# A change to a kernel

A Trainium2 kernel in raw Bass. Each change is traced through the code before it is run; then its result is given, and at the end why.

## The inputs

From the reference program:

~~~python
D_MODEL = 1024
BATCH = 1
SEQ = 1024
DEPTH = 1
GRID_W = 64
CTX_LEN = 256
EPS = 1e-6
NEG_INF = -1e30
ROPE_THETA = 10000.0
N_BRANCH = 3
BRANCH_WIDTH = 512
GDN_HEADS = 4
GDN_DK = 128
GDN_DV = 128
GDN_CHUNK = 64
GDN_CONV = 4
SWA_Q_HEADS = 8
SWA_KV_HEADS = 2
SWA_GROUP = SWA_Q_HEADS // SWA_KV_HEADS
SWA_HEAD_DIM = 64
SWA_WINDOW = 128
SWA_BLOCK = 128
LRU_WIDTH = 512
LRU_BLOCKS = 8
LRU_CONV = 4
LRU_C = 8.0
N_EXPERTS = 16
EXPERT_HIDDEN = 2048
EC_CAPACITY = 2
IN_SIZES = (GDN_HEADS * GDN_DK, GDN_HEADS * GDN_DK, GDN_HEADS * GDN_DV, GDN_HEADS * GDN_DV,
            2 * GDN_HEADS, 2 * GDN_HEADS,
            SWA_Q_HEADS * SWA_HEAD_DIM, SWA_KV_HEADS * SWA_HEAD_DIM, SWA_KV_HEADS * SWA_HEAD_DIM,
            LRU_WIDTH, LRU_WIDTH,
            N_BRANCH * D_MODEL)
IN_SPLITS = tuple(sum(IN_SIZES[:i + 1]) for i in range(len(IN_SIZES) - 1))
D_IN = sum(IN_SIZES)
kernel_name = 'hybrid_gdn_swa_rglru_ecmoe_prefix_dit'
F32 = jnp.float32
~~~

The reference program's inputs, by name, type and shape:

~~~text
x: float32 [1, 1024, 1024]
c: float32 [1, 1024]
ctx: float32 [1, 256, 1024]
c_ctx: float32 [1024]
w_ada: float32 [1, 1024, 6144]
b_ada: float32 [1, 6144]
norm1_g: float32 [1, 1024]
norm2_g: float32 [1, 1024]
w_in: float32 [1, 1024, 6928]
gdn_conv_w: float32 [1, 4, 1536]
gdn_a_log: float32 [1, 2, 4]
gdn_dt_bias: float32 [1, 2, 4]
gdn_onorm_g: float32 [1, 128]
swa_qnorm_g: float32 [1, 64]
swa_knorm_g: float32 [1, 64]
swa_sink: float32 [1, 8]
lru_conv_w: float32 [1, 4, 512]
lru_conv_b: float32 [1, 512]
lru_gate_w: float32 [1, 2, 2, 8, 64, 64]
lru_gate_b: float32 [1, 2, 2, 512]
lru_lambda: float32 [1, 2, 512]
w_branch: float32 [1, 3, 512, 1024]
w_out: float32 [1, 1024, 1024]
w_router: float32 [1, 1024, 16]
w_exp_gate: float32 [1, 16, 1024, 2048]
w_exp_up: float32 [1, 16, 1024, 2048]
w_exp_down: float32 [1, 16, 2048, 1024]
~~~

## The kernel

This version passes the check below. Parts that the changes do not touch are left out, as marked.

~~~python
from contextlib import ExitStack
import concourse.bass as bass
from concourse import mybir
from concourse.alu_op_type import AluOpType as ALU
# ... lines 5 to 10 stand in the diff
KD = D // P
SEQ, CTX = 1024, 256
CT, XT = CTX // P, SEQ // P
NT = CT + XT
TOK = CTX + SEQ
EPS = 1e-6
BIG = 1e30
GH, GC = 4, 64
W5 = 512
C5 = W5 // P
SH, SKV, HD = 8, 2, 64
NQK = SH + SKV
KEYS = 3 * P + CTX
NE, EH = 16, 2048
CAP = 2 * SEQ // NE
Q0, Z0, AB0, S0, XR0, Y0, G0 = 0, 1536, 2048, 2064, 2832, 3344, 3856
PCOL = dict(cc=KD * 2, b_ada=2 * KD, n1=KD, gconv=48, lconv=16, lconvb=4, lgb=16, lam=8, onorm=1)
PROW = dict(alog=8, dtb=8, qkg=NQK * HD, sink=SH)
PCON = dict(ident=P, ones=P, ident64=GC, blk=P, tri128=2 * P, tri=2 * GC, md=2 * GC, mdt=2 * GC, strict=2 * GC)
PSWA = dict(smask=3 * KEYS, cos=XT * 32, sin=XT * 32)
def offsets(widths):
    at, out = 0, {}
    for name, w in widths.items():
        out[name] = (at, at + w)
        at += w
    return out, at
PCOL_AT, PCOL_N = offsets(PCOL)
PROW_AT, PROW_N = offsets(PROW)
PCON_AT, PCON_N = offsets(PCON)
PSWA_AT, PSWA_N = offsets(PSWA)
class Core:
    def __init__(self, nc, io, ctx):
        self.nc, self.io, self.ctx = nc, io, ctx
        self.ps = ctx.enter_context(nc.psum_tensor("ps", [P, 8, 512], F32))
        self.col = self.keep("col_params", [P, PCOL_N])
        self.row = self.keep("row_params", [P, PROW_N])
        self.con = self.keep("tables", [P, PCON_N])
        self.mods = self.keep("mods", [P, 2 * KD, 2])
        self.silu_c = self.keep("silu_c", [P, KD, 2])
        self.scale1 = self.keep("scale1", [P, KD, 2])
        self.hT = None
    def keep(self, name, shape, dt=F32):
        return self.ctx.enter_context(self.nc.sbuf_tensor(name, shape, dt))
    def sem(self, name):
        self.sems.append(self.nc.alloc_semaphore(name=name))
        return self.sems[-1]
    def phase(self, build, *args):
        self.sems = []
        build(self, *args)
        self.nc.clear_and_free_semaphores(self.sems)
        self.nc.all_engine_barrier()
# ... lines 62 to 67 left out
    def k(self, name):
        a, b = PCON_AT[name]
        return self.con[:, a:b]
# ... lines 71 to 73 left out
def adaln(core):
    nc, io, ps = core.nc, core.io, core.ps
    NG, GW = 2 * D // 512, 512
    s_par, s_ld = core.sem("ada_params"), [core.sem(f"ada_w{i}") for i in range(NG)]
    s_silu, s_mm, s_row, s_col, s_ev, s_sc = (core.sem("ada_" + n) for n in (
        "silu", "multiplied", "rows_kept", "columns", "biased", "scale"))
    w_view = io["w_ada"].rearrange("(k p) n -> p k n", p=P)
    with ExitStack() as ctx:
        w = ctx.enter_context(nc.sbuf_tensor("w_ada_sb", [P, NG, KD, GW], F32))
        rows = ctx.enter_context(nc.sbuf_tensor("ada_rows", [2, NG, GW], F32))
# ... lines 84 to 86 left out
        def _(sp):
            sp.dma_start(core.col[:], io["col"]).then_inc(s_par, 16)
            for g in range(NG):
                sp.dma_start(w[:, g], w_view[:, :, g * GW:(g + 1) * GW]).then_inc(s_ld[g], 16)
            sp.dma_start(core.con[:], io["con"]).then_inc(s_par, 16)
            sp.dma_start(core.row[:], io["row"]).then_inc(s_par, 16)
        @block.scalar
        def _(act):
            act.wait_ge(s_par, 48)
            nc.scalar.activation(core.silu_c[:], cc, ACT.Silu).then_inc(s_silu, 1)
            for g in range(NG):
                act.wait_ge(s_mm, g + 1)
                nc.scalar.copy(rows[:, g, :], ps[0:2, g, :]).then_inc(s_row, 1)
        @block.tensor
        def _(pe):
            def columns(g):
                pe.wait_ge(s_row, g + 1)
                for n in range(GW // P):
                    at = 2 * (g * GW // P + n)
                    tr = nc.tensor.transpose(ps[:, NG, at:at + 2], rows[:, g, n * P:(n + 1) * P], core.k("ident")[0:2, 0:2])
                return tr
# ... lines 108 to 128 left out
def norm1(core):
    nc, io, ps = core.nc, core.io, core.ps
    hT = core.hT
# ... lines 132 to 135 left out
    H = KD // 2
    with ExitStack() as ctx:
# ... lines 138 to 141 left out
        ident = core.k("ident")
# ... lines 143 to 149 left out
        def _(sp):
            def body(i, _, peeled):
                for j in range(2):
                    if not peeled:
                        sp.wait_ge(s_xn, 2 * (i - 1) + j + 1)
                    sp.dma_start(x[:, j, :], x_view[2 * i + j]).then_inc(s_ld[j], 16)
            rounds(sp, body)
        @block.scalar
        def _(act):
            def body(i, x_tiles, peeled):
                for j in range(2):
                    t = 2 * i + j
                    act.wait_ge(s_ld[j], 16 * i + 16)
                    if not (peeled and j == 0):
                        act.wait_ge(s_rt, t)
                    nc.scalar.activation(junk[:], x[:, j, :], ACT.Square, accum_out=st[:, j, 0:1]).then_inc(s_sq, 1)
                    act.wait_ge(s_v, t + 1)
                    nc.scalar.activation(st[:, j, 2:3], st[:, j, 1:2], ACT.Sqrt).then_inc(s_rt, 1)
                for j in range(2):
                    t = 2 * i + j
                    act.wait_ge(s_tr, t + 1)
                    for k in range(H):
                        ev = nc.scalar.activation(
                            hT[:, k, bass.ts(t, P)], ps[:, 2 * j, k * P:(k + 1) * P], ACT.Identity,
                            scale=core.scale1[:, k, 1 - x_tiles:2 - x_tiles],
                            bias=shift1[:, k, 1 - x_tiles:2 - x_tiles])
                    ev.then_inc(s_ea, 1)
            rounds(act, body)
        @block.vector
        def _(dve):
            def body(i, x_tiles, peeled):
                for j in range(2):
                    t = 2 * i + j
                    dve.wait_ge(s_sq, t + 1)
                    nc.vector.tensor_scalar(st[:, j, 1:2], st[:, j, 0:1], 1.0 / D, EPS, ALU.mult, ALU.add).then_inc(s_v, 1)
                    dve.wait_ge(s_rt, t + 1)
                    nc.vector.reciprocal(st[:, j, 3:4], st[:, j, 2:3]).then_inc(s_r, 1)
                    dve.wait_ge(s_r, t + 1)
                    if not peeled:
                        dve.wait_ge(s_tr, 2 * (i - 1) + j + 1)
                    nc.vector.tensor_scalar(xn[:, j, :], x[:, j, :], st[:, j, 3:4], None, ALU.mult).then_inc(s_xn, 1)
                for j in range(2):
                    t = 2 * i + j
                    dve.wait_ge(s_tr, t + 1)
                    for k in range(H, KD):
                        ev = nc.vector.tensor_scalar(
                            hT[:, k, bass.ts(t, P)], ps[:, 2 * j + 1, (k - H) * P:(k - H + 1) * P],
                            core.scale1[:, k, 1 - x_tiles:2 - x_tiles], shift1[:, k, 1 - x_tiles:2 - x_tiles],
                            ALU.mult, ALU.add)
                    ev.then_inc(s_ed, 1)
            rounds(dve, body)
        @block.tensor
        def _(pe):
            def body(i, _, peeled):
                for j in range(2):
                    t = 2 * i + j
                    pe.wait_ge(s_xn, t + 1)
                    if not peeled:
                        pe.wait_ge(s_ea, 2 * (i - 1) + j + 1)
                        pe.wait_ge(s_ed, 2 * (i - 1) + j + 1)
                    for k in range(KD):
                        tr = nc.tensor.transpose(ps[:, 2 * j + k // H, (k % H) * P:(k % H + 1) * P],
                                                 xn[:, j, k * P:(k + 1) * P], ident)
                    tr.then_inc(s_tr, 1)
            rounds(pe, body)
class Serial:
    def __init__(self, eng, sem, base=0):
        self.eng, self.sem, self.base, self.n = eng, sem, base, 0
    def __call__(self, ins):
        ins.then_inc(self.sem, 1)
        self.n += 1
        self.eng.wait_ge(self.sem, self.base + self.n)
# ... lines 222 to 233 left out
def load_w_in(core, sp, dst, col, width, sem):
    sp.dma_start(dst, core.io["w_in"].rearrange("(k p) n -> p k n", p=P)[:, :, col:col + width]).then_inc(sem, 16)
PIECES = ((0, CTX, 2 * CTX - CTX), (CTX, 512, 512), (CTX + 512, 512, 1024))
PADDED = 2 + CTX + 1 + 2 + SEQ + 1
PAD_AT = (2, 2 + CTX + 1 + 2)
CONV = PADDED - 3
def lru(core):
    nc, io, ps, hT = core.nc, core.io, core.ps, core.hT
    gy = core.branch[2]
    s_w = [core.sem(f"lru_w{i}") for i in range(2)]
# ... lines 244 to 251 left out
    with ExitStack() as ctx:
        def sb(name, shape):
            return ctx.enter_context(nc.sbuf_tensor(name, shape, F32))
        w = sb("lru_w_in", [P, 2, KD, W5])
        wl = w[:, 0]
# ... lines 257 to 270 left out
        def _(sp):
            load_w_in(core, sp, w[:, 0], XR0, W5, s_w[0])
            load_w_in(core, sp, w[:, 1], Y0, W5, s_w[1])
            sp.dma_start(lgw[:].rearrange("p d g c n -> p (d g c n)"), io["lgw"]).then_inc(s_lgw, 16)
            for r in range(4):
                sp.dma_start(core.late_mods[32 * r:32 * r + 1, :], io["b_late"][r:r + 1, :]).then_inc(s_bias, 16)
            sp.dma_start(core.late[64:65, 0, :], io["n2_row"]).then_inc(s_bias, 16)
            for g in range(4 * D // 512):
# ... lines 279 to 282 left out
                sp.dma_start(wl, io["w_ada"].rearrange("(k p) n -> p k n", p=P)
                             [:, :, 2 * D + 512 * g:2 * D + 512 * g + 512]).then_inc(s_lw, 16)
# ... lines 285 to 298 left out
        def _(pe):
            for c in range(C5):
                if c == 0:
                    pe.wait_ge(s_w[0], 16)
# ... lines 303 to 310 left out
            def project_y(c):
                if c == 0:
                    pe.wait_ge(s_w[1], 16)
# ... lines 314 to 437 left out
def swa_project(core, qT, kT, V):
    nc, io, ps, hT = core.nc, core.io, core.ps, core.hT
    flat = ps[:].rearrange("p b n -> p (b n)")
    s_w, s_zero, s_con = core.sem("swa_w"), core.sem("swa_zeroed"), core.sem("swa_tables")
# ... lines 442 to 444 left out
    with ExitStack() as ctx:
        def sb(name, shape):
            return ctx.enter_context(nc.sbuf_tensor(name, shape, F32))
# ... lines 448 to 464 left out
        def _(sp):
            sp.dma_start(core.swa_con[:], io["swa_con"]).then_inc(s_con, 16)
# ... lines 467 to 488 left out
        def _(pe):
            def transposes(n):
# ... lines 491 to 495 left out
                for i in pairs:
                    tr = nc.tensor.transpose(flat[:, o + i * P:o + (i + 1) * P],
                                             dst[:, n % 2, 2 * i:2 * i + 2, :].rearrange("p h d -> p (h d)"),
                                             core.k("ident"))
                tr.then_inc(s_tr, 1)
            pe.wait_ge(s_w, 16)
# ... lines 502 to 516 left out
        def _(act):
            def keep(n):
                act.wait_ge(s_tr, n + 1)
                o = 2048 + 1024 * (n % 2)
                if n >= CT:
                    nc.scalar.copy(qT[:, :, (n - CT) * P:(n - CT + 1) * P],
                                   flat[:, o:o + 512].rearrange("p (g q) -> p g q", g=4))
                at = PADK + n * P if n < CT else P + (n - CT) * P
                nc.scalar.copy(kT[:, at:at + P], flat[:, o + 512:o + 640]).then_inc(s_ev, 1)
            for n in range(NT):
# ... lines 527 to 532 left out
                nc.scalar.copy(V[:, (1 + XT + 1 + n) if n < CT else 1 + n - CT, :], bank(n)[:, 640:768]).then_inc(s_v, 1)
# ... lines 534 to 539 left out
        def _(dve):
# ... lines 541 to 543 left out
            for n in range(NT):
# ... lines 545 to 570 left out
                for lo, x, y, op in ((0, 0, 1, ALU.subtract), (32, 2, 3, ALU.add)):
                    v.tensor_tensor(q_dst[:, :, :, lo:lo + 32], m[:, x, 0:NQ].rearrange("p (v g) d -> p v g d", v=2),
                                    m[:, y, 0:NQ].rearrange("p (v g) d -> p v g d", v=2), op)
                    last = v.tensor_tensor(dst[:, b, NQ:, lo:lo + 32], m[:, x, NQ:], m[:, y, NQ:], op)
                last.then_inc(s_rope, 1)
            dve.wait_ge(s_zero, 1)
def swa_attend(core, qT, kT, V):
    nc, io, ps = core.nc, core.io, core.ps
# ... lines 579 to 583 left out
    with ExitStack() as ctx:
        def sb(name, shape):
            return ctx.enter_context(nc.sbuf_tensor(name, shape, F32))
# ... lines 587 to 595 left out
        def _(pe):
            def turned(m):
# ... lines 598 to 603 left out
                for i in range(5):
# ... lines 605 to 607 left out
                    tr = nc.tensor.transpose(o, pr[:, m % 3, i * P:(i + 1) * P], core.k("ident"))
                tr.then_inc(s_tr, 1)
# ... lines 610 to 664 left out
        def _(act):
            def kept(m):
# ... lines 667 to 672 left out
                nc.scalar.copy(PT[:, kv, 4, g, :], ps[:, 5, lo:lo + P]).then_inc(s_pt, 1)
# ... lines 674 to 685 left out
    core.branch[1] = core.keep("branch_swa", [P, C5, SEQ])
    with ExitStack() as ctx:
        def sb(name, shape):
            return ctx.enter_context(core.nc.sbuf_tensor(name, shape, F32))
        core.swa_con = sb("swa_tables_sb", [P, PSWA_N])
# ... lines 691 to 695 left out
        def sb(name, shape):
            return ctx.enter_context(core.nc.sbuf_tensor(name, shape, F32))
# ... lines 698 to 700 left out
def gdn_project(core, G):
    nc, io, ps, hT = core.nc, core.io, core.ps, core.hT
# ... lines 703 to 705 left out
    s_w = [core.sem(f"gdn_w{i}") for i in range(2)]
    names = ("padded", "projected", "raw_kept", "conv", "silu", "by_tokens", "squares", "means", "roots", "dve_steps",
             "tok_kept", "turned_back", "turned_kept")
    s_pad, s_mm, s_raw, s_cv, s_si, s_tt, s_sq, s_ss, s_rt, s_dve, s_tk, s_tb, s_tbk = (core.sem("gdnp_" + n) for n in names)
    with ExitStack() as ctx:
        def sb(name, shape):
            return ctx.enter_context(nc.sbuf_tensor(name, shape, F32))
# ... lines 713 to 715 left out
        si = sb("gdn_silu", [P, PADDED])
# ... lines 717 to 722 left out
        TURN = 3072
# ... lines 724 to 742 left out
        def _(pe):
            def by_tokens(c):
                pe.wait_ge(s_si, c + 1)
                if c:
                    pe.wait_ge(s_tk, c)
                for t in range(NT):
                    tr = nc.tensor.transpose(tok_ps[:, t, :], si_tile(t), core.k("ident"))
                tr.then_inc(s_tt, 1)
            def turn_back(c):
                pe.wait_ge(s_tk, c + 1)
                tiles = list(range(CT if c < C5 else 0, NT))
                for i in range(0, len(tiles), 4):
# ... lines 755 to 758 left out
                    for j, t in enumerate(group):
                        src = qtok[:, t, :] if c < C5 else G.ktok[:, t, c - C5, :]
                        tr = nc.tensor.transpose(flat[:, TURN + 512 * (n % 2) + j * P:TURN + 512 * (n % 2) + (j + 1) * P],
                                                 src, core.k("ident"))
                    tr.then_inc(s_tb, 1)
            for c in range(CH):
                pe.wait_ge(s_w[(c // 2) % 2], 16 * (c // 4 + 1))
# ... lines 766 to 778 left out
        def _(act):
            def turned_kept(c):
                tiles = list(range(CT if c < C5 else 0, NT))
                for i in range(0, len(tiles), 4):
# ... lines 783 to 785 left out
                    nc.scalar.copy(dst, flat[:, TURN + 512 * (n % 2):TURN + 512 * (n % 2) + count * P]).then_inc(s_tbk, 1)
            for c in range(CH + 1):
                if c < CH:
# ... lines 789 to 792 left out
                    nc.scalar.copy(raw[:, c % 2, PAD_AT[1]:PAD_AT[1] + SEQ], flat[:, 512:1536]).then_inc(s_raw, 1)
# ... lines 794 to 796 left out
                    nc.scalar.activation(si[:, 0:CONV], cv[:, 0:CONV], ACT.Silu).then_inc(s_si, 1)
                if 1 <= c:
# ... lines 799 to 806 left out
                    else:
                        nc.scalar.copy(G.vtok[:, :, b - 2 * C5, :], tok_ps).then_inc(s_tk, 1)
# ... lines 809 to 811 left out
        def _(dve):
# ... lines 813 to 815 left out
            for c in range(CH + 1):
                if c < CH:
                    dve.wait_ge(s_raw, c + 1)
                    if c:
                        dve.wait_ge(s_si, c)
# ... lines 821 to 841 left out
def gdn_gates(core, G):
    nc, io, ps, hT = core.nc, core.io, core.ps, core.hT
    s_w, s_ab, s_dve, s_x, s_z, s_be, s_g, s_sum, s_gb, s_e = (core.sem("gdng_" + n) for n in (
        "w", "projected", "dve_steps", "shifted", "exp", "beta", "decay", "summed", "sums_kept", "exps"))
    with ExitStack() as ctx:
        def sb(name, shape):
            return ctx.enter_context(nc.sbuf_tensor(name, shape, F32))
# ... lines 849 to 858 left out
        def _(pe):
            pe.wait_ge(s_w, 16)
# ... lines 861 to 883 left out
        def _(dve):
# ... lines 885 to 896 left out
            v.tensor_tensor(t2[:], total, G.gb[:], ALU.subtract).then_inc(s_gb, 1)
# ... lines 898 to 900 left out
def gdn_scan(core, G):
    nc, io, ps, hT = core.nc, core.io, core.ps, core.hT
# ... lines 903 to 912 left out
    s_gmm, s_gcp = core.sem("gate_multiplied"), core.sem("gate_copied")
    with ExitStack() as ctx:
# ... lines 915 to 917 left out
        def sb(name, shape):
            return [ctx.enter_context(nc.sbuf_tensor(f"gdns_{name}{d}", shape, F32)) for d in range(2)]
        rows, D, DT, bm = (sb(n, [P, GH, GC]) for n in ("rows", "D", "DT", "bm"))
# ... lines 921 to 928 left out
        ident, ones = core.k("ident"), core.k("ones")
# ... lines 930 to 953 left out
        def _(sp):
            def load(g, slot):
                sp.dma_start(gw[slot], io["w_gates"][g].rearrange("p (k n) -> p k n", k=KD)).then_inc(s_gw[slot], 16)
# ... lines 957 to 970 left out
        def _(pe):
            mmul = nc.tensor.matmul
            def fill(s, stage):
                place = STAGES * s + stage
                for n in range(FILL * place, min(FILL * place + FILL, JOBS * KD)):
                    job, k = divmod(n, KD)
                    g, half = divmod(job, 2)
# ... lines 978 to 1095 left out
        def _(dve):
# ... lines 1097 to 1137 left out
            def new_v(s, d, i):
# ... lines 1139 to 1141 left out
                v.tensor_tensor(flat(vn[d][h]), flat(u[d][h]), bank(d, 0)[h, :], ALU.subtract).then_inc(q["v_new"], 1)
            def new_state(s, d, i):
                q, c, t = S[d], chunk(d, i), tile_of(s, d)
                last = GC - 1 if d == 0 else 0
# ... lines 1146 to 1183 left out
        def _(act):
            def exps(s, d):
                q = S[d]
                act.wait_ge(q["diffs"], s + 1)
                nc.scalar.activation(D[d][:], D[d][:], ACT.Exp, scale=-1.0).then_inc(q["exp_D"], 1)
# ... lines 1189 to 1195 left out
            def keep_PT(s, d, lev):
# ... lines 1197 to 1203 left out
                nc.scalar.copy(XP[d][:, :, 1, :], heads(bank(d, 2)[:, 0:256])).then_inc(q["PT"], 1)
            def keep_P(s, d, lev):
                q = S[d]
                act.wait_ge(q["powers"], LEVELS * s + lev)
                nc.scalar.copy(Pw[d][:], heads(bank(d, 0)[:, 0:256])).then_inc(q["Pk"], 1)
            def keep_w(s, d):
                act.wait_ge(S[d]["uw"], s + 1)
                nc.scalar.copy(wT[d][:, :, 0:GC], heads(bank(d, 2)[:, 0:256]))
                nc.scalar.copy(wT[d][:, :, GC:P], heads(bank(d, 0)[:, 0:256])).then_inc(S[d]["w_kept"], 1)
            def copy_gates(s, a, b):
                for j in jobs_between(STAGES * s + a, STAGES * s + b):
# ... lines 1215 to 1217 left out
                    nc.scalar.copy(gl[:, j % 2, :], ps[:, 3 + 4 * (j % 2), :]).then_inc(s_gcp, 1)
# ... lines 1219 to 1234 left out
        def _(pool):
            g = nc.gpsimd
            tri_full = core.k("tri128").rearrange("p (d c j) -> p d c j", d=2, c=2)
            for s in range(NT):
# ... lines 1239 to 1248 left out
                for d in BOTH:
# ... lines 1250 to 1252 left out
                    g.tensor_tensor(bm[d][:], bm[d][:], D[d][:], ALU.mult).then_inc(q["beta_mask"], 1)
# ... lines 1254 to 1272 left out
def gdn_finish(core):
    nc, io, ps, hT = core.nc, core.io, core.ps, core.hT
    oT = core.branch[0]
    flat = ps[:].rearrange("p b n -> p (b n)")
    s_w, s_sq, s_ss, s_mean, s_rt, s_dve, s_dg, s_rows, s_mm, s_z, s_n, s_y = (core.sem("gdnf_" + n) for n in (
        "w", "squares", "sums", "means", "roots", "dve_steps", "diagonals", "rows", "projected", "silu", "normed", "done"))
    with ExitStack() as ctx:
        def sb(name, shape):
            return ctx.enter_context(nc.sbuf_tensor(name, shape, F32))
# ... lines 1282 to 1292 left out
        def _(pe):
# ... lines 1294 to 1299 left out
            pe.wait_ge(s_w, 16)
            for n in range(2 * C5):
                c, half = divmod(n, 2)
# ... lines 1303 to 1314 left out
        def _(act):
# ... lines 1316 to 1318 left out
            for n in range(2 * C5):
                c, half = divmod(n, 2)
                act.wait_ge(s_mm, n + 1)
                nc.scalar.activation(zs[:, c, 512 * half:512 * half + 512], ps[:, n % 3, :], ACT.Silu).then_inc(s_z, 1)
        @block.vector
        def _(dve):
# ... lines 1325 to 1333 left out
                v.tensor_tensor(diag[:, t % 2], core.k("ident").unsqueeze(1).broadcast_to([P, GH, P]),
                                st[:, 2, t, :].unsqueeze(2).broadcast_to([P, GH, P]), ALU.mult).then_inc(s_dg, 1)
# ... lines 1336 to 1341 left out
            v.tensor_tensor(oT[:], oT[:], zs[:], ALU.mult).then_inc(s_y, 1)
            dve.wait_ge(s_y, 1)
def gdn(core, dump=None):
# ... lines 1345 to 1354 left out
def dump_many(core, parts):
    nc = core.nc
    s = nc.alloc_semaphore(name="dumped")
    with nc.Block() as block:
        @block.sync
        def _(sp):
            for at, ap in parts:
# ... lines 1362 to 1366 left out
                sp.dma_start(core.io["out"][:, at:at + n], src).then_inc(s, 16)
            sp.wait_ge(s, 16 * len(parts))
def merge(core, mixT):
    nc, io, ps = core.nc, core.io, core.ps
    s_w, s_gl = [core.sem(f"mix_w{i}") for i in range(2)], [core.sem(f"mix_logits{i}") for i in range(2)]
    s_mm, s_sg, s_dve, s_m, s_sum = (core.sem("mix_" + n) for n in ("multiplied", "sigmoids", "dve_steps", "banks_read", "summed"))
    with ExitStack() as ctx:
        def sb(name, shape):
            return ctx.enter_context(nc.sbuf_tensor(name, shape, F32))
# ... lines 1376 to 1379 left out
        def _(sp):
            def body(i, first):
                for b in range(2):
                    if not first:
                        sp.wait_ge(s_mm, 4 * (i - 1) + 2 * b + 2)
                    sp.dma_start(wb[:, b].rearrange("p i k n -> p (i k n)"), io["w_mix"][2 * i + b]).then_inc(s_w[b], 16)
                    for half in range(2):
                        if not (first and b == 0):
                            sp.wait_ge(s_sum, 4 * i + 2 * b + half - 1)
                        sp.dma_start(sg[:, half].rearrange("p g t -> p (g t)"),
                                     core.gate_dram[2 * i + b, half].rearrange("p g t -> p (g t)")).then_inc(s_gl[half], 16)
# ... lines 1391 to 1394 left out
        def _(pe):
            def body(i, first):
                for b in range(2):
                    pe.wait_ge(s_w[b], 16 * i + 16)
                    for half in range(2):
                        if not (first and b == 0):
                            pe.wait_ge(s_m, 4 * i + 2 * b + half - 1)
                        for g in range(3):
                            for k in range(C5):
                                mm = nc.tensor.matmul(ps[:, 3 * half + g, :], wb[:, b, g, k, :],
                                                      core.branch[g][:, k, 512 * half:512 * half + 512],
                                                      start=(k == 0), stop=(k == C5 - 1))
                        mm.then_inc(s_mm, 1)
# ... lines 1408 to 1417 left out
        def _(dve):
            v = nc.vector
            with dve.Fori(0, KD // 2) as i:
                step = Serial(dve, s_dve, 4 * i)
                for b in range(2):
                    for half in range(2):
                        dve.wait_ge(s_sg, 4 * i + 2 * b + half + 1)
                        dve.wait_ge(s_mm, 4 * i + 2 * b + half + 1)
                        v.tensor_tensor(sg[:, half], sg[:, half], ps[:, 3 * half:3 * half + 3, :], ALU.mult).then_inc(s_m, 1)
                        dve.wait_ge(s_m, 4 * i + 2 * b + half + 1)
                        step(v.tensor_tensor(sg[:, half, 0, :], sg[:, half, 0, :], sg[:, half, 1, :], ALU.add))
                        v.tensor_tensor(mixT[:, bass.ds(2 * i + b, 1), 512 * half:512 * half + 512].rearrange("p a t -> p (a t)"),
                                        sg[:, half, 0, :], sg[:, half, 2, :], ALU.add).then_inc(s_sum, 1)
def mod_rows(core, rows):
    nc, ps = core.nc, core.ps
    s_sc, s_mm, s_cp = (core.sem("rows_" + n) for n in ("scaled", "spread", "kept"))
    with ExitStack() as ctx:
# ... lines 1435 to 1450 left out
        def _(act):
            for n, (r, q) in enumerate(JOBS):
                act.wait_ge(s_mm, n + 1)
                nc.scalar.copy(dest[r][:, 512 * q:512 * q + 512], ps[:, n, :]).then_inc(s_cp, 1)
            act.wait_ge(s_cp, len(JOBS))
def project_out(core, mixT, rows, affT, h2_dram):
    nc, io, ps = core.nc, core.io, core.ps
    s_w, s_x, s_o, s_h = core.sem("out_w"), [core.sem(f"out_x_in{i}") for i in range(2)], \
# ... lines 1459 to 1462 left out
    with ExitStack() as ctx:
        def sb(name, shape):
            return ctx.enter_context(nc.sbuf_tensor(name, shape, F32))
# ... lines 1466 to 1476 left out
        def _(sp):
            sp.dma_start(w[:], io["w_out"].rearrange("(k p) n -> p k n", p=P)).then_inc(s_w, 16)
            sp.dma_start(wr[:], io["w_router"].rearrange("(k p) n -> p k n", p=P)).then_inc(s_w, 16)
# ... lines 1480 to 1493 left out
        def _(pe):
            def route(t):
# ... lines 1496 to 1498 left out
                for k in range(KD):
                    tr = nc.tensor.transpose(ps[:, 4 + k // 4, (k % 4) * P:(k % 4 + 1) * P],
                                             h2[:, t % 2, k * P:(k + 1) * P], core.k("ident"))
                tr.then_inc(s_tr, 1)
# ... lines 1503 to 1507 left out
                for k in range(KD):
                    mm = nc.tensor.matmul(ps[:, 6, 0:NE], h2T[:, t % 2, k, :], wr[:, k, :], start=(k == 0), stop=(k == KD - 1))
                mm.then_inc(s_lg, 1)
            def turn_probs(t):
# ... lines 1512 to 1514 left out
                nc.tensor.transpose(ps[0:NE, 7, 0:P], pr[:, t % 2, :], core.k("ident")).then_inc(s_pt, 1)
            pe.wait_ge(s_w, 32)
# ... lines 1517 to 1529 left out
        def _(act):
            def keep_turned(t):
# ... lines 1532 to 1534 left out
                nc.scalar.copy(h2T[:, t % 2].rearrange("p k t -> p (k t)"),
                               ps[:, 4:6, :].rearrange("p b n -> p (b n)")).then_inc(s_tk, 1)
            def route(t):
# ... lines 1538 to 1540 left out
                nc.scalar.activation(pr[:, t % 2, :], ps[:, 6, 0:NE], ACT.Exp, bias=st[:, 5:6], accum_out=st[:, 6:7]).then_inc(s_ex, 1)
# ... lines 1542 to 1555 left out
        def _(dve):
            v = nc.vector
            step = Serial(dve, s_dve)
            def softmax(t):
                dve.wait_ge(s_lg, t + 1)
                v.tensor_reduce(st[:, 5:6], ps[:, 6, 0:NE], AX, ALU.max, negate=True).then_inc(s_mx, 1)
# ... lines 1562 to 1565 left out
                v.tensor_copy(affT[:, t * P:(t + 1) * P], ps[0:NE, 7, 0:P]).then_inc(s_ak, 1)
            for t in range(XT):
# ... lines 1568 to 1576 left out
                v.tensor_scalar(st[:, 1:2], st[:, 0:1], 1.0 / D, EPS, ALU.mult, ALU.add).then_inc(s_ss, 1)
# ... lines 1578 to 1583 left out
                v.tensor_tensor(h2[:, b, :], h2[:, b, :], rows[:, 2, :], ALU.add).then_inc(s_h2, 1)
                if t:
                    softmax(t - 1)
            softmax(XT - 1)
            dve.wait_ge(s_ak, XT)
def choose(core, affT, idx, gate):
    nc, ps = core.nc, core.ps
    ROUNDS = CAP // 8
    s_dve, s_sel, s_tr, s_end = (core.sem("topk_" + n) for n in ("steps", "chosen", "turned", "kept"))
    with ExitStack() as ctx:
        best = ctx.enter_context(nc.sbuf_tensor("topk_best", [NE, CAP], F32))
        at = ctx.enter_context(nc.sbuf_tensor("topk_at", [NE, CAP], U32))
        at_f = ctx.enter_context(nc.sbuf_tensor("topk_at_f", [NE, CAP], F32))
        block = ctx.enter_context(nc.Block())
        @block.vector
        def _(dve):
            v = nc.vector
            step = Serial(dve, s_dve)
            for i in range(ROUNDS):
                b8, a8 = best[:, 8 * i:8 * i + 8], at[:, 8 * i:8 * i + 8]
                step(v.max(b8, affT[:]))
                step(v.max_index(a8, b8, affT[:]))
                step(v.match_replace(affT[:], b8, affT[:], -1.0))
            v.tensor_copy(at_f[:], at[:]).then_inc(s_sel, 1)
            dve.wait_ge(s_tr, 1)
            v.tensor_copy(idx[:, 0:NE], ps[:, 0, 0:NE])
            v.tensor_copy(gate[:], ps[:, 0, 64:64 + NE]).then_inc(s_end, 1)
            dve.wait_ge(s_end, 1)
        @block.tensor
        def _(pe):
            pe.wait_ge(s_sel, 1)
            nc.tensor.transpose(ps[:, 0, 0:NE], at_f[:], core.k("ident")[0:NE, 0:NE])
# ... lines 1616 to 1767 stand in the diff
    with ExitStack() as ctx:
        def sb(name, shape, dt=F32):
            return ctx.enter_context(nc.sbuf_tensor(name, shape, dt))
        mixT = sb("mixT", [P, KD, SEQ])
        core.phase(merge, mixT)
        rows = sb("mod_rows_sb", [P, 3, D])
        core.phase(mod_rows, rows)
        if dump == "mixT":
            return dump_sbuf(core, mixT[:].rearrange("p a b -> p (a b)"))
        core.phase(project_out, mixT, rows, core.affT, h2_dram)
    if dump == "x1":
        return
    return h2_dram
def program(nc, io, upto=99, dump=None):
    with ExitStack() as whole:
        core = Core(nc, io, whole)
        core.late = core.keep("gain_and_affinities", [P, 2, D])
# ... lines 1785 to 1792 stand in the diff
            core.phase(norm1)
            core.branch = [core.keep("branch_gdn", [P, C5, SEQ]), None, None]
            if dump in (None, "gdn", "gdnp", "x1"):
                gdn(core, dump)
            if dump == "gdnp":
                return
            if dump == "gdn":
                return dump_sbuf(core, core.branch[0][:].rearrange("p a b -> p (a b)"))
            core.late_mods = core.keep("late_mods", [P, D])
            core.branch[2] = core.keep("branch_lru", [P, C5, SEQ])
            if dump in (None, "lru", "x1"):
                core.phase(lru)
            if dump == "lru":
                return dump_sbuf(core, core.branch[2][:].rearrange("p a b -> p (a b)"))
            swa(core)
            if dump == "swa":
                return dump_sbuf(core, core.branch[1][:].rearrange("p a b -> p (a b)"))
            h2_dram = tail(core, dump)
            if dump:
                return
        core.phase(choose, core.affT, idx, gate)
        core.phase(experts, idx, gate, h2_dram)
def dump_sbuf(core, ap):
    nc = core.nc
    s = nc.alloc_semaphore(name="dumped")
    with nc.Block() as block:
        @block.sync
        def _(sp):
            sp.dma_start(core.io["out"], ap).then_inc(s, 16)
            sp.wait_ge(s, 16)
def host_arrays(i):
    import numpy as np
# ... lines 1825 to 1830 left out
    cc = np.stack([by_chunk(g["c"][0]), by_chunk(g["c_ctx"])], axis=2).reshape(P, -1)
    gconv = by_chunk(g["gdn_conv_w"][0]).reshape(P, 4, 12).transpose(0, 2, 1).reshape(P, -1)
    lconv = by_chunk(g["lru_conv_w"][0]).reshape(P, 4, 4).transpose(0, 2, 1).reshape(P, -1)
    col = dict(cc=cc, b_ada=by_chunk(g["b_ada"][0][:2 * D]), n1=by_chunk(g["norm1_g"][0]),
               gconv=gconv, lconv=lconv, lconvb=by_chunk(g["lru_conv_b"][0]), lgb=by_chunk(g["lru_gate_b"][0].reshape(4, W5)),
               lam=by_chunk(g["lru_lambda"][0]), onorm=g["gdn_onorm_g"][0].reshape(P, 1))
    col = np.concatenate([col[n].reshape(P, w) for n, w in PCOL.items()], axis=1)
# ... lines 1838 to 1862 left out
    con = dict(ident=np.eye(P), ones=np.ones((P, P)), ident64=lo == j, blk=same, tri128=tri128, tri=tri, md=md, mdt=mdt,
               strict=strict, smask=np.concatenate(sm, 1), cos=by_tile(np.cos(ang)), sin=by_tile(np.sin(ang)))
    swa_con = np.concatenate([np.asarray(con[n], f) for n in PSWA], axis=1)
    con = np.concatenate([np.asarray(con[n], f) for n in PCON], axis=1)
# ... lines 1867 to 1873 left out
    wb = g["w_branch"][0].copy()
    wb[1] = wb[1].reshape(2, 4, HD, D).transpose(1, 0, 2, 3).reshape(W5, D)
    w_mix = wb.reshape(3, C5, P, KD, P).transpose(3, 2, 0, 1, 4).reshape(KD, P, -1)
    wg, wu, wd = g["w_exp_gate"][0], g["w_exp_up"][0], g["w_exp_down"][0]
    pieces = np.empty((NE, 12, P, 4096), f)
    for q in range(4):
        for u, a in enumerate((wg, wu)):
            pieces[:, 2 * q + u] = a[:, :, 512 * q:512 * q + 512].reshape(NE, KD, P, 512).transpose(0, 2, 1, 3).reshape(NE, P, -1)
        pieces[:, 8 + q] = wd[:, 512 * q:512 * q + 512].reshape(NE, 4, P, D).transpose(0, 2, 1, 3).reshape(NE, P, -1)
    return {
        "tokens": np.concatenate([g["ctx"][0], g["x"][0]], axis=0), "col": col, "row": row, "con": con, "swa_con": swa_con,
        "b_late": g["b_ada"][0][2 * D:].reshape(4, D), "n2_row": g["norm2_g"][0].reshape(1, D), "w_ada": g["w_ada"][0], "w_in": w_in, "lgw": lgw.reshape(P, -1), "w_gates": w_gates, "w_mix": w_mix,
        "w_out": g["w_out"][0], "w_router": g["w_router"][0], "w_experts": pieces,
    }
def kernel(**inputs):
# ... lines 1889 to 1893 left out
    io = {n: nc.dram_tensor(n, a.shape, F32, kind="ExternalInput").ap() for n, a in arrays.items()}
    io["out"] = nc.dram_tensor("out", [SEQ, D], F32, kind="ExternalOutput").ap()
    program(nc, io)
    r = run(nc, [arrays], core_ids=[0])
    return np.asarray(r.results[0]["out"]).reshape(1, SEQ, D)
~~~

## The check

Each version is built for the chip and then run in the instruction-level simulator with its race detector on. The run must end, and the outputs must be finite and agree with the reference within bounds. A version can fail by a data race, a semaphore race, a deadlock, NaN or inf, wrong values, a read of memory that it has not written, or a refusal by the build. The simulator fills memory that was never written with NaN and refuses most reads of bytes that still belong to an earlier tile.

## Change 1, to the kernel above

~~~diff
--- before.py
+++ after.py
@@ -5,6 +5,7 @@
 ACT = mybir.ActivationFunctionType
 F32 = mybir.dt.float32
 U32 = mybir.dt.uint32
+F32R = mybir.dt.float32r
 AX = mybir.AxisListType.X
 P = 128
 D = 1024
@@ -1616,152 +1617,183 @@
             nc.tensor.transpose(ps[:, 0, 64:64 + NE], best[:], core.k("ident")[0:NE, 0:NE]).then_inc(s_tr, 1)
 def experts(core, idx, gate, h2_dram):
     nc, io, ps = core.nc, core.io, core.ps
-    PIECES_E, RING, FN = 12, 6, EH // 512
+    PIECES_E, RING, SPLIT, FN = 12, 3, 3, EH // 512
     s_w = [core.sem(f"moe_w{i}") for i in range(RING)]
-    s_xs, s_xt, s_xk = [core.sem(f"moe_gathered{i}") for i in range(2)], core.sem("moe_x_turned"), core.sem("moe_x_kept")
-    s_piece, s_gu, s_si, s_hid, s_ht, s_hk, s_dn, s_y, s_gc = (core.sem("moe_" + n) for n in (
-        "piece_used", "gate_up", "silu", "hidden", "hidden_turned", "hidden_kept", "down", "y", "gate_copied"))
-    s_add = core.sem("moe_added")
+    s_hi, s_lo, s_piece = core.sem("moe_w_high"), core.sem("moe_w_low"), core.sem("moe_piece_used")
+    s_xs, s_xt, s_xh, s_xl = (core.sem("moe_x_" + n) for n in ("gathered", "turned", "high", "low"))
+    s_si, s_hid, s_ht, s_hh, s_hl, s_gc, s_y, s_add = (core.sem("moe_" + n) for n in (
+        "silu", "hidden", "hidden_turned", "hidden_high", "hidden_low", "gate_copied", "y", "added"))
     with ExitStack() as ctx:
         def sb(name, shape, dt=F32):
             return ctx.enter_context(nc.sbuf_tensor(name, shape, dt))
         w = sb("moe_w", [P, RING, 4096])
-        gcur = sb("moe_gate", [P, 2])
-        xs, xT = sb("moe_x", [P, 2, D]), sb("moe_xT", [P, 2, KD, P])
-        si, hid, hT = sb("moe_silu_sb", [P, 2, 512]), sb("moe_hidden_sb", [P, 2, 512]), sb("moe_hiddenT", [P, FN, 4, P])
-        y = sb("moe_y_sb", [P, 2, D])
+        wh, wl = sb("moe_w_high_sb", [P, SPLIT, 4096], F32R), sb("moe_w_low_sb", [P, SPLIT, 4096], F32R)
+        xs, xh, xl = sb("moe_x", [P, D]), sb("moe_xT_high", [P, KD, P], F32R), sb("moe_xT_low", [P, KD, P], F32R)
+        si, hid = sb("moe_silu_sb", [P, 2, 512]), sb("moe_hidden_sb", [P, 2, 512])
+        hh, hl = sb("moe_hiddenT_high", [P, FN, 4, P], F32R), sb("moe_hiddenT_low", [P, FN, 4, P], F32R)
+        y, gcur = sb("moe_y_sb", [P, D]), sb("moe_gate", [P, 1])
         block = ctx.enter_context(nc.Block())
         pieces = io["w_experts"]
-        def piece(j, e):
-            return w[:, j % RING, :]
+        turned = ps[:, 4:6, :].rearrange("p b n -> p (b n)")
+        def every_expert(eng, body):
+            body(0, True)
+            with eng.Fori(1, NE) as e:
+                body(e, False)
         @block.sync
         def _(sp):
-            def load(e, j):
-                sp.dma_start(w[:, j % RING, :], pieces[e, j]).then_inc(s_w[j % RING], 16)
-            for j in range(RING):
-                load(0, j)
-            for j in range(RING, PIECES_E):
-                sp.wait_ge(s_piece, j - RING + 1)
-                load(0, j)
-            with sp.Fori(1, NE) as e:
+            def body(e, first):
                 for j in range(PIECES_E):
-                    sp.wait_ge(s_piece, PIECES_E * e + j - RING + 1)
-                    load(e, j)
+                    if not (first and j < RING):
+                        sp.wait_ge(s_lo, PIECES_E * e + j - RING + 1)
+                    sp.dma_start(w[:, j % RING, :], pieces[e, j]).then_inc(s_w[j % RING], 16)
+            every_expert(sp, body)
         @block.gpsimd
         def _(pool):
             g = nc.gpsimd
             def gather(e):
-                g.indirect_dma_start(xs[:, e % 2, :], None, h2_dram,
-                                     bass.IndirectOffsetOnAxis(ap=idx[:, e:e + 1], axis=0)).then_inc(s_xs[e % 2], 16)
-            def add(e):
+                g.indirect_dma_start(xs[:], None, h2_dram,
+                                     bass.IndirectOffsetOnAxis(ap=idx[:, e:e + 1], axis=0)).then_inc(s_xs, 16)
+            gather(0)
+            for e in range(NE):
+                if e + 1 < NE:
+                    pool.wait_ge(s_xt, e + 1)
+                    gather(e + 1)
                 pool.wait_ge(s_y, e + 1)
                 if e:
                     pool.wait_ge(s_add, 16 * e)
-                g.indirect_dma_start(io["out"], bass.IndirectOffsetOnAxis(ap=idx[:, e:e + 1], axis=0), y[:, e % 2, :], None,
+                g.indirect_dma_start(io["out"], bass.IndirectOffsetOnAxis(ap=idx[:, e:e + 1], axis=0), y[:], None,
                                      compute_op=ALU.add).then_inc(s_add, 16)
-            gather(0)
-            for e in range(NE):
-                if e + 1 < NE:
-                    if e:
-                        pool.wait_ge(s_xt, e)
-                    gather(e + 1)
-                add(e)
             pool.wait_ge(s_add, 16 * NE)
         @block.tensor
         def _(pe):
-            def multiply(out, lhsT, rhs, ks, first, last):
+            def product(out, lhs, rhs, ks, first, last):
                 for n, k in enumerate(ks):
-                    mm = nc.tensor.matmul(out, lhsT(k), rhs(k), start=(first and n == 0), stop=(last and n == len(ks) - 1))
+                    for m, (a, b) in enumerate(((0, 0), (0, 1), (1, 0))):
+                        mm = nc.tensor.matmul(out, lhs(a, k), rhs(b, k), start=(first and n == 0 and m == 0),
+                                              stop=(last and n == len(ks) - 1 and m == 2))
                 return mm
-            def body(i, peeled):
-                for b in range(2):
-                    e = 2 * i + b
-                    pe.wait_ge(s_xs[b], 16 * i + 16)
-                    if not (peeled and b == 0):
-                        pe.wait_ge(s_hk, FN * e)
-                    for k in range(KD):
-                        tr = nc.tensor.transpose(ps[:, 4 + k // 4, (k % 4) * P:(k % 4 + 1) * P],
-                                                 xs[:, b, k * P:(k + 1) * P], core.k("ident"))
-                    tr.then_inc(s_xt, 1)
-                    pe.wait_ge(s_xk, e + 1)
-                    def turn(n):
-                        pe.wait_ge(s_hid, FN * e + n + 1)
-                        if n >= 2:
-                            pe.wait_ge(s_hk, FN * e + n - 1)
-                        for f in range(4):
-                            tr = nc.tensor.transpose(ps[:, 4 + n % 2, f * P:(f + 1) * P],
-                                                     hid[:, n % 2, f * P:(f + 1) * P], core.k("ident"))
-                        tr.then_inc(s_ht, 1)
-                    for n in range(FN):
-                        if not (peeled and b == 0 and n < 2):
-                            pe.wait_ge(s_hid, FN * e + n - 1)
-                        for u in range(2):
-                            j = 2 * n + u
-                            pe.wait_ge(s_w[j % RING], 16 * (2 * e + j // RING + 1))
-                            wj = piece(j, e).rearrange("p (k n) -> p k n", k=KD)
-                            mm = multiply(ps[:, 2 * (n % 2) + u, :], lambda k: xT[:, b, k, :], lambda k: wj[:, k, :],
-                                          range(KD), True, True)
-                            mm.then_inc(s_piece, 1)
-                        if n:
-                            turn(n - 1)
-                    for n in range(FN):
-                        j = 2 * FN + n
-                        pe.wait_ge(s_w[j % RING], 16 * (2 * e + j // RING + 1))
-                        if n == FN - 1:
-                            turn(n)
-                        pe.wait_ge(s_hk, FN * e + n + 1)
-                        if n == 0 and not (peeled and b == 0):
-                            pe.wait_ge(s_y, e)
-                        wj = piece(j, e).rearrange("p (f n) -> p f n", f=4)
-                        for half in range(2):
-                            mm = multiply(ps[:, 6 + half, :], lambda f: hT[:, n, f, :],
-                                          lambda f: wj[:, f, 512 * half:512 * half + 512], range(4), n == 0, n == FN - 1)
-                        mm.then_inc(s_piece, 1)
+            def turn_x(e):
+                pe.wait_ge(s_xs, 16 * e + 16)
+                for k in range(KD):
+                    tr = nc.tensor.transpose(turned[:, k * P:(k + 1) * P], xs[:, k * P:(k + 1) * P], core.k("ident"))
+                tr.then_inc(s_xt, 1)
+            def body(e, first, last=False):
+                def part(j, b, k, n):
+                    return (wh, wl)[b][:, j % SPLIT, :].rearrange("p (k n) -> p k n", n=n)[:, k]
+                def turn(n):
+                    pe.wait_ge(s_hid, FN * e + n + 1)
+                    if n >= 2:
+                        pe.wait_ge(s_hl, FN * e + n - 1)
+                    for f in range(4):
+                        tr = nc.tensor.transpose(ps[:, 4 + n % 2, f * P:(f + 1) * P],
+                                                 hid[:, n % 2, f * P:(f + 1) * P], core.k("ident"))
+                    tr.then_inc(s_ht, 1)
+                pe.wait_ge(s_xl, e + 1)
+                for j in range(2 * FN):
+                    n, u = divmod(j, 2)
+                    if u == 0 and not (first and n < 2):
+                        pe.wait_ge(s_hid, FN * e + n - 1)
+                    pe.wait_ge(s_lo, PIECES_E * e + j + 1)
+                    product(ps[:, 2 * (n % 2) + u, :], lambda a, k: (xh, xl)[a][:, k, :], lambda b, k: part(j, b, k, 512),
+                            range(KD), True, True).then_inc(s_piece, 1)
+                    if u and n:
+                        turn(n - 1)
+                for n in range(FN):
+                    j = 2 * FN + n
+                    pe.wait_ge(s_lo, PIECES_E * e + j + 1)
+                    pe.wait_ge(s_hl, FN * e + n + 1)
+                    if n == 0 and not first:
+                        pe.wait_ge(s_y, e)
+                    for half in range(2):
+                        mm = product(ps[:, 6 + half, :], lambda a, f: (hh, hl)[a][:, n, f, :],
+                                     lambda b, f: part(j, b, f, D)[:, 512 * half:512 * half + 512], range(4), n == 0, n == FN - 1)
+                    mm.then_inc(s_piece, 1)
+                    if n == 0:
+                        turn(FN - 1)
+                    if n == 1 and not last:
+                        pe.wait_ge(s_hl, FN * e + FN)
+                        turn_x(e + 1)
+            turn_x(0)
             body(0, True)
-            with pe.Fori(1, NE // 2) as i:
-                body(i, False)
+            with pe.Fori(1, NE - 1) as e:
+                body(e, False)
+            body(NE - 1, False, True)
         @block.scalar
         def _(act):
-            def body(i, peeled):
-                for b in range(2):
-                    e = 2 * i + b
-                    act.wait_ge(s_xt, e + 1)
-                    nc.scalar.copy(xT[:, b].rearrange("p k t -> p (k t)"), ps[:, 4:6, :].rearrange("p b n -> p (b n)")).then_inc(s_xk, 1)
-                    for n in range(FN + 1):
-                        if n < FN:
-                            act.wait_ge(s_piece, PIECES_E * e + 2 * n + 2)
-                            if not (peeled and b == 0 and n < 2):
-                                act.wait_ge(s_hid, FN * e + n - 1)
-                            nc.scalar.activation(si[:, n % 2, :], ps[:, 2 * (n % 2), :], ACT.Silu).then_inc(s_si, 1)
-                        if n:
-                            act.wait_ge(s_ht, FN * e + n)
-                            if n == 1 and not (peeled and b == 0):
-                                act.wait_ge(s_y, e)
-                            nc.scalar.copy(hT[:, n - 1].rearrange("p f t -> p (f t)"), ps[:, 4 + (n - 1) % 2, :]).then_inc(s_hk, 1)
+            def x_high(e):
+                act.wait_ge(s_xt, e + 1)
+                nc.scalar.copy(xh[:].rearrange("p k t -> p (k t)"), turned).then_inc(s_xh, 1)
+            def body(e, first, last=False):
+                def keep(n):
+                    act.wait_ge(s_ht, FN * e + n + 1)
+                    nc.scalar.copy(hh[:, n].rearrange("p f t -> p (f t)"), ps[:, 4 + n % 2, :]).then_inc(s_hh, 1)
+                for j in range(PIECES_E):
+                    act.wait_ge(s_w[j % RING], 16 * (PIECES_E // RING * e + j // RING + 1))
+                    if not (first and j < SPLIT):
+                        act.wait_ge(s_piece, PIECES_E * e + j - SPLIT + 1)
+                    nc.scalar.copy(wh[:, j % SPLIT, :], w[:, j % RING, :]).then_inc(s_hi, 1)
+                    if j in (3, 5, 7, 9):
+                        n = (j - 3) // 2
+                        act.wait_ge(s_piece, PIECES_E * e + 2 * n + 2)
+                        if not (first and n < 2):
+                            act.wait_ge(s_hid, FN * e + n - 1)
+                        nc.scalar.activation(si[:, n % 2, :], ps[:, 2 * (n % 2), :], ACT.Silu).then_inc(s_si, 1)
+                    if j in (5, 7, 9):
+                        keep((j - 5) // 2)
+                    if j == 10:
+                        keep(FN - 1)
+                if not last:
+                    x_high(e + 1)
+            x_high(0)
             body(0, True)
-            with act.Fori(1, NE // 2) as i:
-                body(i, False)
+            with act.Fori(1, NE - 1) as e:
+                body(e, False)
+            body(NE - 1, False, True)
         @block.vector
         def _(dve):
             v = nc.vector
-            def body(i, peeled):
-                for b in range(2):
-                    e = 2 * i + b
-                    for n in range(FN):
+            def x_low(e):
+                dve.wait_ge(s_xh, e + 1)
+                v.tensor_tensor(xl[:].rearrange("p k t -> p (k t)"), turned,
+                                xh[:].rearrange("p k t -> p (k t)").bitcast(F32), ALU.subtract).then_inc(s_xl, 1)
+            def result(e, first=False):
+                v.tensor_copy(gcur[:], gate[:, e:e + 1] if isinstance(e, int) else gate[:, bass.ds(e, 1)]).then_inc(s_gc, 1)
+                dve.wait_ge(s_gc, e + 1)
+                dve.wait_ge(s_piece, PIECES_E * e + PIECES_E)
+                if not first:
+                    dve.wait_ge(s_add, 16 * e)
+                v.scalar_tensor_tensor(y[:], ps[:, 6:8, :].rearrange("p b n -> p (b n)"), gcur[:],
+                                       core.moe_gain[:], ALU.mult, ALU.mult).then_inc(s_y, 1)
+            def body(e, first, second=False, last=False):
+                def keep(n):
+                    dve.wait_ge(s_hh, FN * e + n + 1)
+                    v.tensor_tensor(hl[:, n].rearrange("p f t -> p (f t)"), ps[:, 4 + n % 2, :],
+                                    hh[:, n].rearrange("p f t -> p (f t)").bitcast(F32), ALU.subtract).then_inc(s_hl, 1)
+                for j in range(PIECES_E):
+                    dve.wait_ge(s_hi, PIECES_E * e + j + 1)
+                    v.tensor_tensor(wl[:, j % SPLIT, :], w[:, j % RING, :], wh[:, j % SPLIT, :].bitcast(F32),
+                                    ALU.subtract).then_inc(s_lo, 1)
+                    if j == 1 and not first:
+                        result(e - 1, second)
+                    if j in (3, 5, 7, 9):
+                        n = (j - 3) // 2
                         dve.wait_ge(s_si, FN * e + n + 1)
-                        if not (peeled and b == 0 and n < 2):
+                        if not (first and n < 2):
                             dve.wait_ge(s_ht, FN * e + n - 1)
                         v.tensor_tensor(hid[:, n % 2, :], si[:, n % 2, :], ps[:, 2 * (n % 2) + 1, :], ALU.mult).then_inc(s_hid, 1)
-                    v.tensor_copy(gcur[:, b:b + 1], gate[:, bass.ds(e, 1)]).then_inc(s_gc, 1)
-                    dve.wait_ge(s_gc, e + 1)
-                    dve.wait_ge(s_piece, PIECES_E * e + PIECES_E)
-                    if not peeled:
-                        dve.wait_ge(s_add, 16 * (e - 1))
-                    v.scalar_tensor_tensor(y[:, b, :], ps[:, 6:8, :].rearrange("p b n -> p (b n)"), gcur[:, b:b + 1],
-                                           core.moe_gain[:], ALU.mult, ALU.mult).then_inc(s_y, 1)
+                    if j in (5, 7, 9):
+                        keep((j - 5) // 2)
+                    if j == 10:
+                        keep(FN - 1)
+                if not last:
+                    x_low(e + 1)
+            x_low(0)
             body(0, True)
-            with dve.Fori(1, NE // 2) as i:
-                body(i, False)
+            body(1, False, second=True)
+            with dve.Fori(2, NE - 1) as e:
+                body(e, False)
+            body(NE - 1, False, last=True)
+            result(NE - 1)
 def tail(core, dump):
     nc = core.nc
     h2_dram = nc.dram_tensor("h2_rows", [SEQ, D], F32, kind="Internal").ap()
@@ -1785,8 +1817,7 @@
         core.moe_gain, core.affT = core.late[:, 0, :], core.late[0:NE, 1, :]
         core.gate_dram = nc.dram_tensor("gate_logits", [KD, 2, P, 3, 512], F32, kind="Internal").ap()
         idx, gate = core.keep("expert_tokens", [P, NE], U32), core.keep("expert_gates", [P, NE])
-        if dump != "moe_only":
-            core.phase(adaln)
+        core.phase(adaln)
         with ExitStack() as mixers:
             core.ctx = mixers
             core.hT = core.keep("hT", [P, KD, TOK])
~~~

### Trace

1. The diff, hunk by hunk.
   - A new name, `F32R`.
   - The `experts` header: RING goes from 6 to 3, SPLIT is 3, and there are new semaphores s_hi, s_lo, s_xh, s_xl, s_hh and s_hl. s_xs becomes a single semaphore.
   - Buffers: `w` has 3 slots; `wh`, `wl`, `xh`, `xl`, `hh` and `hl` are F32R; `xs`, `y` and `gcur` become single.
   - Sync: a load now waits on s_lo. Pool: one gather buffer, and the add follows s_y.
   - Tensor: each product is three matmuls, and `turn_x` for the next expert is moved into the down stage. Banks are 0-3 gate/up, 4-5 turned, 6-7 down.
   - Scalar: high copies, Silu and `keep`. Vector: low subtractions, hid, `keep` and a delayed `result`.
   - `program`: adaln always runs.

2. Space in bytes per partition. `w`, `wh` and `wl` take 3 x 49152 = 147456. xs, xh and xl take 12288, si and hid 8192, hh and hl 16384, y 4096 and gcur 4, giving 188420. Kept tensors: col 133 x 4 = 532, row 664 x 4 = 2656, con 1216 x 4 = 4864, mods, silu_c and scale1 256, late 8192, idx and gate 128, giving 16628. The sum is 205048, against about 208 KiB = 212992 by the Trainium skill's SBUF page. `mixers` closes before `core.phase(experts, ...)`. It fits by 7944, which leaves room for small padding.

3. Operand legality. `nc.scalar.copy(wh[...], w[...])` writes F32R from F32, and the vector subtraction reads wh through `.bitcast(F32)` and writes F32R. Both matmul operands are F32R and the output is F32 PSUM, 512 wide, one bank. The transposes stay F32 with F32 `ident`. `x_low` and `keep` take one PSUM input and one SBUF input; the PSUM page's limit is one PSUM tensor. The weight subtraction has two SBUF inputs, both from partition 0. Every F32R byte read by a matmul comes from an instruction that writes F32R. Whether the builder demands more is not visible.

4. Weight ring. Let G = 12e + j. The load waits `s_lo >= G-2`, so piece G-3 has been subtracted. Did the scalar engine also finish reading it? The vector engine waited `s_hi >= G-2` before that subtraction, so yes. Count in s_w[j%3]: four loads an expert, and the wait is `16 * (PIECES_E // RING * e + j // RING + 1)`. At e=0, j=3 it is 32; at e=1, j=0 it is 80; at e=15, j=11 it is 1024. These match, because 12 is a multiple of 3. Could two loads on one slot overlap and blur the count? Load G needs s_lo of G-3, which lies behind the full s_w of G-3. Closed.

5. Split ring. The wh write of G waits `s_piece >= G-2`, so the matmuls on piece G-3 are complete. The wl write waits `s_hi >= G+1`, which carries the same fact. PE reads after `s_lo >= G+1`. s_piece rises 8 + 4 = 12 an expert. First trips j=0..2 of expert 0 skip the wait and the slots are fresh. At e=1, j=0 the wait is 10: piece 9 used slot 0, the correct one.

6. Banks 0-3. Expert 0 n=2 waits `s_hid >= 1`, which is hid of n=0. At e=1, n=0 the wait is 3, hid of n=2 on banks 0 and 1; n=1 waits 4. Scalar reads the gate bank before s_si and vector reads the up bank before s_hid, so one wait covers both. The si slot waits s_hid of n-2. The hid slot waits `s_ht >= 4e+n-1`, the turn of n-2.

7. Banks 4-5. Before turn(0), PE waited `s_xl >= e+1`, after both readers of the turned x. turn(2) and turn(3) wait s_hl 4e+1 and 4e+2. After down n=1, PE waits `s_hl >= 4e+4` and then turns x for e+1. Vector reads each bank only after s_hh or s_xh, so it does not meet the scalar read of that bank. The PSUM page makes even two readers of one bank a collision; these waits separate them.

8. Does early `turn_x(e+1)` damage xh or xl still in use? Their last reader in expert e is piece 7. `x_high(e+1)` follows the scalar wait `s_piece >= 12e+9` at j=11, and x_low follows s_xh. Safe. hh[:, n] for e+1 is written after scalar waited `s_piece >= 12(e+1)+2`, past all of expert e; hl follows s_hh.

9. Is there a cycle? Expert e, in order.
   - Scalar j=3 copies after piece count 12e+1, then needs 12e+2. Of what vector does in expert e, PE pieces 0 and 1 need only s_lo 12e+2, and vector j=1 comes before `result(e-1)`, so they are released.
   - `result(e-1)` needs piece count 12e, already produced from s_lo 12e, and s_add 16(e-1). Pool issued add e-2 after s_y e-1. Free.
   - Vector j=3 low precedes its wait for s_si 4e+1; scalar j=3 gives it. PE piece 3, then turn(0), then scalar j=5 `keep(0)`, then vector j=5 `keep(0)`.
   - Piece 5 needs vector j=5 low, before that keep. Scalar j=7 needs count 12e+6, met. Piece 7 needs vector j=7 low, released by scalar's copy 7 at count 12e+5.
   - Down n=0 needs s_lo 12e+9, s_hl 4e+1 and s_y e, the last given at vector j=1.
   - turn(3) needs hid 4e+4: vector j=9 after scalar j=9, which needs count 12e+8. Met before down.
   - Scalar j=10 `keep(3)` needs s_ht 4e+4, given after down n=0. Vector j=10 keep(3) follows, and then turn_x.
   - Copy 11 needs count 12e+9, already met. x_high(e+1) needs turn_x, which does not need piece 11. Down n=3 needs s_lo 12e+12: vector j=11, before x_low. No cycle.

10. Pool. In iteration e it waits `s_xt >= e+1`, gathers e+1 into xs, then waits s_y e+1. turn_x(e+1) needs that gather and it is issued before the s_y wait. xs is overwritten only after its transposes. For e=15 no gather is issued; PE's last body has last=True and turns nothing. s_xs reaches 256 and is waited at 16e+16 by turn_x; one gather is in flight at a time.

11. y and banks 6-7. `result(e)` waits `s_add >= 16*e`, so adds 0 to e-1 have landed, including the reader of y. result(0) skips it through `second`. result runs for 0 in body(1), 1 to 13 in the loop over 2..14, 14 in body(15), and 15 at the end: sixteen. PE restarts banks 6-7 after `s_y >= e`.

12. gcur is now one column: can the copy for e overwrite it while result(e-1) still reads it? PE's down n=0 of e waited s_y e, so count 12e+9 follows it; scalar waited for that count at j=11, and vector waited s_hi 12e+12 before the next copy. Ordered even for result(15). The same-engine read after write goes through `dve.wait_ge(s_gc, e + 1)`, as the Trainium skill's VectorE page requires.

13. Accumulation: in gate/up, start is set only at n=0, m=0 and stop only at the final m=2. In down it is first=(n==0) per half, in its own bank, so transposes between in banks 4-5 clear no bits there. The three terms high-high, high-low and low-high omit only low-low, a tiny error.

14. End. Pool waits 256. The final values of s_hl, s_ht, s_hh, s_xl, s_lo and s_piece (64, 64, 64, 16, 192, 192) are each waited by a reader. The adaln condition was already true for dump=None.

15. No fault stands. The riskiest access is the turn of the next x into banks 4-5 during down, closed by `pe.wait_ge(s_hl, FN * e + FN)`. What remains is builder treatment of F32R. The forecast is a pass.

Verdict before the run: it passes the check (chance of passing: 86 in 100).

### Result

The version passed the check.

## Why change 1 passed

A near version was refused by the build:

~~~text
AssertionError: ran out of SBUF while allocating tensor moe_hiddenT_low (dt.float32r[128, 4, 4, 128]); need 8192B, have 3680B (base=225664, top=229344)
  line 1845, in program: core.phase(experts, idx, gate, h2_dram)
  line 60, in phase: build(self, *args)
  line 1633, in experts: hh, hl = sb("moe_hiddenT_high", [P, FN, 4, P], F32R), sb("moe_hiddenT_low", [P, FN, 4, P], F32R)
  line 1628, in sb: return ctx.enter_context(nc.sbuf_tensor(name, shape, dt))
~~~

From that version to this one:

~~~diff
--- before.py
+++ after.py
@@ -1618,5 +1618,5 @@
 def experts(core, idx, gate, h2_dram):
     nc, io, ps = core.nc, core.io, core.ps
-    PIECES_E, RING, SPLIT, FN = 12, 4, 3, EH // 512
+    PIECES_E, RING, SPLIT, FN = 12, 3, 3, EH // 512
     s_w = [core.sem(f"moe_w{i}") for i in range(RING)]
     s_hi, s_lo, s_piece = core.sem("moe_w_high"), core.sem("moe_w_low"), core.sem("moe_piece_used")
~~~

The tightest place that the change touches is SBUF space in `experts`. The change adds two F32R split buffers, `wh` and `wl`, of 49152 bytes each per partition. The smaller weight ring in the line that prevents failure, `PIECES_E, RING, SPLIT, FN = 12, 3, 3, EH // 512`, gives back three slots, 49152 bytes, which is half of what they take.

The near version had RING 4, and its message reads "need 8192B, have 3680B (base=225664, top=229344)". Its `w`, `wh`, `wl`, `xs`, `xh`, `xl`, `si`, `hid` and `hh` sum to 192512, so 33152 bytes lay below them. One ring slot is 16384 bytes. With RING 3 the base at `hl` becomes 209280. Adding 8192, then `y` at 4096 and `gcur` at 4, ends at 221572, so 7772 bytes remain before any padding of `gcur`. The rule, that all live tensors must fit under the allocator's top, comes from the message.

The smaller ring stays ordered. The load of piece G waits `sp.wait_ge(s_lo, PIECES_E * e + j - RING + 1)`, and vector's subtraction follows `s_hi`, so both readers of the slot are done. The count in `16 * (PIECES_E // RING * e + j // RING + 1)` holds because 12 is a multiple of 3. Nothing here settles chip behaviour.

The trace in hindsight. The forecast was right. Step 2 decided it: its buffer total of 188420 is correct and the fit is real. Its "It fits by 7944" is false by the message: the room left is 7772, because 33152 bytes, not 16384 plus 16628 = 33012, lie below `experts` (140 more), and the top is 229344, not 229376 (32 less). The conclusion stands.

Steps 4 to 12 recount correctly, including 1024 for the last `s_w` wait and sixteen results. The result settles step 3's open doubt for build and simulator: the builder accepts the F32R writes, the `.bitcast(F32)` reads and the F32R matmuls. It also agrees with step 13 that omitting the low-low product stays within the bounds.

To carry over. When a change adds split copies beside a weight ring, add every tensor live in that phase in bytes per partition, kept ones and scratch included, and recheck the ring's waits for the new slot count.
